# A change to a kernel

A Trainium2 kernel in raw Bass. Each change is traced through the code before it is run; then its result is given, and at the end why.

## The inputs

From the reference program:

~~~python
D_MODEL = 2048
BATCH = 1
SEQ = 256
DEPTH = 1
PLE_DIM = 256
ATTN_WIDTH = D_MODEL // 2
CONV_WIDTH = D_MODEL - ATTN_WIDTH
HEAD_DIM = 64
N_Q_HEADS = ATTN_WIDTH // HEAD_DIM
N_KV_HEADS = 4
GQA_GROUP = N_Q_HEADS // N_KV_HEADS
KV_WIDTH = N_KV_HEADS * HEAD_DIM
WINDOW = 128
BLOCK = 128
ROT_DIM = HEAD_DIM // 4
ROPE_THETA = 500000.0
CONV_K = 3
CONV_GROUPS = 16
EPS = 1e-6
NEG_INF = -1e30
SEG_WIDTHS = (ATTN_WIDTH, KV_WIDTH, KV_WIDTH, ATTN_WIDTH,
              CONV_WIDTH, CONV_WIDTH, CONV_WIDTH, CONV_WIDTH)
IN_WIDTH = sum(SEG_WIDTHS)
SPLITS = [int(v) for v in np.cumsum(SEG_WIDTHS)[:-1]]
RNN_WIDTH = D_MODEL
RNN_BLOCKS = 16
CONV_WIDTH_2 = 4
RG_C = 8.0
N_HEADS = 16
HEAD_DIM_2 = D_MODEL // N_HEADS
KV_RANK = 512
IDX_HEADS = 16
IDX_DIM = 64
TOPK_MAX = 256
Q_BLOCK = 128
PEER_HEADS = 8
PEER_KEYS = 128
PEER_EXPERTS = PEER_KEYS * PEER_KEYS
PEER_QDIM = 256
PEER_TOPK = 16
PEER_CHUNK = 128
IN_WIDTH_2 = sum(SPLITS_2)
_drawn_inputs = setup_inputs
def setup_inputs(seed=0):
    out = dict(first_inputs(seed))
    for name, value in second_inputs(seed + 1).items():
        if name != "x":
            out[name + "_2"] = value
    return out
def setup_inputs(seed=0):
    import zlib
    import numpy as np
    out = dict(_drawn_inputs(seed))
    spreads = {}
    factors = {'q_norm_gain': 8.0,
     'k_norm_gain': 7.057,
     'attn_sinks': 53.744,
     'ple_gate_norm_gain': 4.661,
     'b_ple_gate': 6.616,
     'ple_norm_gain': 2.919,
     'rg_ba_2': 19.215,
     'rg_bx_2': 11.25,
     'kv_norm_g_2': 3.786,
     'idx_ln_g_2': 2.86,
     'idx_ln_b_2': 4.422,
     'conv_b_2': 3.045,
     'norm_ffn_g_2': 3.527}
    for name, (base, spread) in spreads.items():
        noise = np.random.default_rng([zlib.crc32(name.encode()), seed]).standard_normal(out[name].shape)
        drawn = base * np.exp(spread * noise) if base else spread * noise
        out[name] = __import__('jax').numpy.asarray(drawn.astype(out[name].dtype))
    for name, factor in factors.items():
        out[name] = (out[name] * factor).astype(out[name].dtype)
    return out
~~~

## The kernel

This version passes the check below. Parts that the changes do not touch are left out, as marked.

~~~python
from contextlib import ExitStack, contextmanager
import numpy as np
import concourse.bass as bass
from concourse import mybir
F32 = mybir.dt.float32
F32R = mybir.dt.float32r
U32 = mybir.dt.uint32
ALU = mybir.AluOpType
ACT = mybir.ActivationFunctionType
X_AXIS = mybir.AxisListType.X
P = 128
S = 256
TT = S // P
D = 2048
KT = D // P
# ... lines 16 to 18 left out
NEG = -1e30
TAKEN = -3e38
QH, KVH, HD = 16, 4, 64
GROUP = QH // KVH
ATTN_W = QH * HD
KV_W = KVH * HD
QKVG_W = 2 * ATTN_W + 2 * KV_W
CONV_J = (D - ATTN_W) // P
# ... lines 27 to 72 left out
class Steps:
# ... lines 74 to 78 left out
    def wait(self):
        self.eng.wait_ge(self.sem, self.offset + self.n)
    @contextmanager
    def turns(self, i, per, count):
        base = self.n
        self.offset = i * per
        yield
        assert self.n - base == per, (self.n - base, per)
        self.offset = 0
        self.n = base + per * count
def build(nc, stream, x, p_t, rows, consts, params, rg_w, ukv, keys_t, out):
    ctx = ExitStack()
    with ctx:
# ... lines 92 to 99 left out
        act_hi = act2[:, :, 0, :]
        act_lo = act2[:, :, 1, :]
# ... lines 102 to 124 left out
        banks = [ctx.enter_context(nc.psum_tensor(f"bank{i}", [P, 512], F32)) for i in range(8)]
# ... lines 126 to 129 left out
        def c(name):
            return cst[:, CONST[name][0]:CONST[name][1]]
        def pa(name):
            return par[:, PARAM[name][0]:PARAM[name][1]]
        ident = c("ident")
# ... lines 135 to 138 left out
        ZT = at(12288, TT * QKVG_W).rearrange("p (t n) -> p t n", t=TT)
        ple_row = at(12288, D)
        gate_row = at(12288, D)
        MIXT = at(17408, KT * S).rearrange("p (k n) -> p k n", k=KT)
# ... lines 143 to 147 left out
        YM = at(26880, TT * ATTN_W).rearrange("p (t n) -> p t n", t=TT)
        SC = at(28928, GROUP * 2 * P)
        ET = at(29952, GROUP * 2 * P)
# ... lines 151 to 153 left out
        CC = at(31488, S)
        CU = at(31744, S + 4)
        CY = at(32004, S)
        CG = at(32260, S)
        CS = at(8192, S)
        CH = at(8448, S)
        CB = at(8704, S)
# ... lines 161 to 234 left out
        esum = stat[:, 76:80]
        esink = stat[:, 80:84]
        rec = stat[:, 84:88]
# ... lines 238 to 277 left out
        act_hi_ready = sem("act_hi_ready")
        act_lo_ready = sem("act_lo_ready")
# ... lines 280 to 290 left out
        conv_gate = sem("conv_gate")
        conv_gate_used = sem("conv_gate_used")
        low_ready = sem("low_ready")
        summed = sem("summed")
        conv_h_used = sem("conv_h_used")
        conv_b_used = sem("conv_b_used")
# ... lines 297 to 300 left out
        exps = sem("exps")
        probs_turned = sem("probs_turned")
        probs_kept = sem("probs_kept")
        mixed = sem("mixed")
        mix_used = sem("mix_used")
        ym_turned = sem("ym_turned")
# ... lines 307 to 388 left out
        def split_hi(act, pair, half, odd, first=False, units=(0, 1)):
            for u in units:
# ... lines 391 to 394 left out
                act.activation(w_hi[:, s, :], raw[:, s, :], ACT.Copy).then_inc(hi_ready, 1)
        def split_lo(dve, pair, half, odd, first=False, units=(0, 1)):
            for u in units:
# ... lines 398 to 401 left out
                dve.tensor_tensor(w_lo[:, s, :], raw[:, s, :], w_hi[:, s, :].bitcast(F32),
                                  ALU.subtract).then_inc(lo_ready, 1)
        def ahead(split, eng, part, i, per, k, units=(0, 1)):
            base = FIRST[part] + k + 2
            split(eng, i * per + base, i * (per // 2) + base // 2, base % 2, units=units)
        def pair_of(part, i, per, k):
            return i * per + (FIRST[part] + k)
        def columns_out(pe, pair, odd, out_ap, units=(0, 1), fills=None):
            for u in units:
                if fills and u == 1:
                    pe.wait_ge(act_lo_ready, fills * KT)
                s = unit_slot(odd, u)
                pe.wait_ge(lo_ready, 2 * pair + u + 1)
                for kk in range(8):
                    k = 8 * u + kk
                    hi = w_hi[:, s, kk * P:(kk + 1) * P]
                    lo = w_lo[:, s, kk * P:(kk + 1) * P]
                    pe.matmul(out_ap, hi, act_hi[:, k, :], start=(k == 0), stop=False)
# ... lines 420 to 425 stand in the diff
            for u in units:
                if fills and u == 1:
                    pe.wait_ge(act_lo_ready, fills * KT)
                s = unit_slot(odd, u)
                pe.wait_ge(hi_ready, 2 * pair + u + 1)
                for kk in range(8):
                    k = 8 * u + kk
                    pe.matmul(bank[:, :], w_hi[:, s, kk * P:(kk + 1) * P],
                              act2[:, k, :, :].rearrange("p a n -> p (a n)"), start=(k == 0), stop=False)
                if u and between:
                    between()
                pe.wait_ge(lo_ready, 2 * pair + u + 1)
                for kk in range(8):
                    k = 8 * u + kk
                    mm = pe.matmul(bank[:, 0:S], w_lo[:, s, kk * P:(kk + 1) * P], act_hi[:, k, :], start=False,
                                   stop=(k == KT - 1))
                mm.then_inc(unit_done, 1)
        def low_half(act, dest, bank):
            act.activation(dest, bank[:, S:2 * S], ACT.Copy).then_inc(low_ready, 1)
        def add_halves(dve, dest, bank, block):
            dve.wait_ge(low_ready, block + 1)
            dve.tensor_tensor(dest, dest, bank[:, 0:S], ALU.add).then_inc(summed, 1)
        def wait_summed(eng, block):
            eng.wait_ge(summed, block + (SUMMED_AT_START + 1))
        def tokens_out(pe, part, i, per, k0, outs, fills, acts=None, units=range(8)):
            high, low = acts or (act_hi, act_lo)
            for uu in units:
                if uu == 4 and fills:
                    pe.wait_ge(act_lo_ready, fills * KT)
                pair = pair_of(part, i, per, k0 + uu // 2)
                s = unit_slot((FIRST[part] + k0 + uu // 2) % 2, uu % 2)
                pe.wait_ge(lo_ready, 2 * pair + uu % 2 + 1)
                for kk in range(2):
                    k = 2 * uu + kk
                    hi = w_hi[:, s, kk * 512:(kk + 1) * 512]
                    lo = w_lo[:, s, kk * 512:(kk + 1) * 512]
                    for t in range(TT):
                        a_hi = high[:, k, t * P:(t + 1) * P]
                        a_lo = low[:, k, t * P:(t + 1) * P]
                        pe.matmul(outs[t], a_hi, hi, start=(k == 0), stop=False)
                        pe.matmul(outs[t], a_hi, lo, start=False, stop=False)
                        mm = pe.matmul(outs[t], a_lo, hi, start=False, stop=(k == KT - 1))
                mm.then_inc(unit_done, 1)
        primed = [y_made, z_saved, early_ready, scored, rg_done, logits_made, hot2, hot_used, conv_b_used,
                  conv_h_used, conv_gate_used, qi_scored, rel_used, xc_ready, th_used, gr_used, head_mixed, ps_made,
                  ps_used, act_ready, qkvg_taken_s, qkvg_taken_v, probs_kept, mix_used, added, gated, rel_ready,
# ... lines 472 to 474 left out
        def _(sp):
# ... lines 476 to 487 left out
            with sp.Fori(1, UNITS // SLOTS) as q:
# ... lines 489 to 504 left out
        def _(pool):
# ... lines 506 to 512 left out
            with pool.Fori(0, TT) as t:
                with pool.Fori(0, KVH) as g:
                    u = t * KVH + g
# ... lines 516 to 520 left out
            with pool.Fori(0, KT) as j:
                wait_summed(pool, block_of("rnn", j, 2, 0))
# ... lines 523 to 527 left out
            wait_summed(pool, block_of("rnn", KT - 1, 2, 1))
            with pool.Fori(0, H2) as h:
                pool.wait_ge(logits_made, h + 1)
                pool.tensor_copy(QS2, QT2[:, bass.ds(h, 1), :].rearrange("p o n -> p (o n)")).then_inc(q_staged, 1)
                for n in range(2):
                    wait_summed(pool, block_of("heads", h, 2, n))
# ... lines 534 to 560 left out
        def _(act):
# ... lines 562 to 576 left out
            def keep_hi(n, gain):
                for k in range(KT):
                    act.wait_ge(turned, n * KT + k + 1)
                    act.activation(act_hi[:, k, :], banks[k % 8][:, 0:S], ACT.Copy, scale=gain[:, k:k + 1])\
                       .then_inc(act_hi_ready, 1)
            def keep_hi_tiles(n, gain, high, b):
                for pair in range(2):
                    act.wait_ge(turned, n * KT + 4 * b + 2 * pair + 2)
                    for kk in range(2):
                        k = 4 * b + 2 * pair + kk
                        act.activation(high[:, k, :], banks[4 + 2 * (b % 2) + pair][:, kk * S:(kk + 1) * S], ACT.Copy,
                                       scale=gain[:, k:k + 1]).then_inc(act_hi_ready, 1)
            act.wait_ge(pt_ready, 16)
            act.activation(act_hi[:, 0:2, :], PT.rearrange("p (k n) -> p k n", k=2), ACT.Copy).then_inc(ple_taken, 1)
# ... lines 591 to 593 left out
            for cb in range(4):
                act.wait_ge(unit_done, cb + 1)
                act.activation(E[:, 0, cb * 512:(cb + 1) * 512], banks[2 * cb][:, :], ACT.Copy).then_inc(ple_taken, 1)
            ahead(split_hi, act, "ple", 0, 2, 0)
            act.wait_ge(const_ready, 32)
            keep_hi(0, pa("norm_gain"))
# ... lines 600 to 603 left out
            def take_qkvg(c_, i, per, k0, n):
# ... lines 605 to 608 left out
                act.activation(ZT[:, 0, bass.ds(c_ * 512, 512)], banks[2 * n][:, :], ACT.Copy)\
# ... lines 610 to 616 left out
            for t in range(TT):
                act.activation(XN[:, t, 0:1280], ZT[:, t, 0:1280], ACT.Square).then_inc(qk_squares, 1)
# ... lines 619 to 623 left out
            for k in range(8):
                act.activation(QT[:, k, :], banks[4 + k // 2][:, (k % 2) * S:(k % 2 + 1) * S], ACT.Copy).then_inc(qk_kept, 1)
# ... lines 626 to 628 left out
            act.activation(YM, ZT[:, :, 1536:2560], ACT.Tanh, scale=0.5).then_inc(silu_tanh, 1)
            with act.Fori(0, CONV_J) as j:
                ahead(split_hi, act, "conv", j, 4, 0)
                act.wait_ge(unit_done, 2 * pair_of("conv", j, 4, 0) + 2)
                act.wait_ge(conv_b_used, j + 1)
                low_half(act, CS, banks[0])
                wait_summed(act, block_of("conv", j, 4, 0))
                act.activation(CG, CS, ACT.Tanh, scale=0.5).then_inc(conv_gate, 1)
                act.wait_ge(sc_max, j + 1)
                for h in range(GROUP):
                    act.activation(SC[:, h * S:(h + 1) * S], SC[:, h * S:(h + 1) * S], ACT.Exp,
                                   bias=nm[:, h:h + 1], accum_out=esum[:, h:h + 1]).then_inc(exps, 1)
                act.activation(esink, dsink, ACT.Exp).then_inc(exps, 1)
                ahead(split_hi, act, "conv", j, 4, 1)
                act.wait_ge(unit_done, 2 * pair_of("conv", j, 4, 1) + 2)
                act.wait_ge(conv_h_used, j + 1)
                low_half(act, CC, banks[1])
                ahead(split_hi, act, "conv", j, 4, 2)
                act.wait_ge(unit_done, 2 * pair_of("conv", j, 4, 2) + 2)
                low_half(act, CH, banks[2])
                act.wait_ge(probs_turned, j + 1)
                act.activation(ET[:, 0:512], banks[6][:, :], ACT.Copy).then_inc(probs_kept, 1)
                act.activation(ET[:, 512:1024], banks[7][:, :], ACT.Copy).then_inc(probs_kept, 1)
                ahead(split_hi, act, "conv", j, 4, 3)
# ... lines 653 to 660 stand in the diff
                for t in range(TT):
                    cols = slice(b * 512, (b + 1) * 512)
                    act.activation(XN[:, t, cols], X[:, t, cols], ACT.Square,
                                   accum_out=ss4[:, 4 * t + b:4 * t + b + 1]).then_inc(squares, 1)
            def root_of_sums(i):
                act.wait_ge(mean_ready, i + 1)
                act.activation(std, ss, ACT.Sqrt).then_inc(std_ready, 1)
            def split_and_square(part, base, i):
                for k in range(16):
                    if k == 15 and part == "w_o":
                        warm_root()
                        block_squares(added, base, 3)
                        root_of_sums(i)
                    ahead(split_hi, act, part, 0, 8, k)
                    if part == "w_out" and k == 6:
                        act.wait_ge(softplus_ready, 1)
                        act.activation(sp_b, sp_a, ACT.Exp, scale=-1.0).then_inc(softplus_ready, 1)
                    if k >= 4 and k % 4 == 1:
                        if part == "w_out":
                            keep_hi_tiles(1, pa("gate_gain"), gate_in_hi, k // 4 - 1)
                        block_squares(added, base, k // 4 - 1)
            act.dma_start(gate_row, rows[1, :, :]).then_inc(row_ready, 16)
            split_and_square("w_out", 0, 2)
            warm_root()
            block_squares(added, 0, 3)
            for b in range(4):
                for k in range(4):
# ... lines 688 to 692 left out
                    if k == 1 and not b:
                        keep_hi_tiles(1, pa("gate_gain"), gate_in_hi, 3)
                        root_of_sums(2)
                    elif k == 1:
                        keep_hi_tiles(2, pa("mix_gain"), act_hi, b - 1)
# ... lines 698 to 700 left out
            for k in range(4):
                ahead(split_hi, act, "ckv", 0, 4, k)
                if k == 1:
                    keep_hi_tiles(2, pa("mix_gain"), act_hi, 3)
# ... lines 705 to 708 left out
            for t in range(TT):
                act.activation(CKV[:, t, :], banks[t][:, :], ACT.Copy, scale=rstd[:, t:t + 1]).then_inc(ckv_kept, 1)
            act.wait_ge(unit_done, 2 * pair_of("kiwi", 0, 2, 0) + 2)
            act.activation(KWT, banks[2][:, 0:S], ACT.Copy).then_inc(kwt_kept, 1)
            ahead(split_hi, act, "kiwi", 0, 2, 0)
            act.wait_ge(kw_turned, 1)
            for t in range(TT):
                act.activation(KW[:, t, 0:80], banks[3][:, t * P:t * P + 80], ACT.Copy, scale=rstd[:, t:t + 1])\
# ... lines 717 to 724 left out
            def index_queries(i, n):
# ... lines 726 to 729 left out
                act.activation(QIS[:, n % 2, :], banks[n % 2][:, 0:S], ACT.Copy).then_inc(qi_kept, 1)
# ... lines 731 to 741 left out
            act.activation(RSTD_ROW, banks[5][:, 0:S], ACT.Copy).then_inc(row_kept, 1)
            act.wait_ge(ki_turned, 1)
            act.activation(KIT, banks[2][:, 0:S], ACT.Copy).then_inc(ki_kept, 1)
            for k in range(RT):
                act.wait_ge(ckv_turned, 2 * (k // 2) + 2)
                act.activation(CKVT[:, k, :], banks[6 + k // 2][:, (k % 2) * S:(k % 2 + 1) * S], ACT.Copy,
                               scale=pa("kv_gain")[:, k:k + 1]).then_inc(ckvt_kept, 1)
            act.dma_start(UKV, ukv[0:1, :, :].rearrange("o p (k n) -> p (o k) n", n=P)).then_inc(ukv_ready, 16)
            with act.Fori(0, IH // 4 - 1) as i:
# ... lines 751 to 754 left out
            ahead(split_hi, act, "rnn", 0, 2, 0, units=(0,))
# ... lines 756 to 788 left out
            def head(h, first=False, last=False):
                act.wait_ge(k_made, h + 1)
                act.wait_ge(logits_made, h + 1)
                act.activation(KTS, banks[2][:, 0:S], ACT.Copy).then_inc(k_kept, 1)
# ... lines 793 to 804 left out
                for t in range(TT):
                    act.activation(LG[:, t, :], LG[:, t, :], ACT.Exp, bias=nm[:, t:t + 1],
                                   accum_out=esum[:, t:t + 1]).then_inc(p_exp, 1)
# ... lines 808 to 817 left out
                act.activation(PTS, banks[5][:, :], ACT.Copy).then_inc(p_kept, 1)
# ... lines 819 to 826 left out
            def copy_halves(dest, bank, pair, block, before):
                act.wait_ge(unit_done, 2 * pair + 2)
                act.wait_ge(pool_summed, block + (5 - before))
                act.activation(dest, bank[:, :], ACT.Copy).then_inc(copied, 1)
# ... lines 831 to 839 left out
            def router_turn(h, first=False):
                def keep_query(a):
                    copy_halves(QUERY_HALVES[:, a, :], banks[a], pair_of("wqu", h, 4, a), h * 4 + a, 4)
                def keep_scores(a):
                    act.wait_ge(ps_made[a], h + 2)
                    act.wait_ge(ps_used[a], h + 1)
                    act.activation(PS[:, a, :, :].rearrange("p t n -> p (t n)"), banks[4 + a][:, 0:S],
                                   ACT.Copy).then_inc(ps_kept[a], 1)
# ... lines 848 to 874 left out
            def save_decoded(i, n):
                wait_summed(act, block_of("u_decode", i, 2, n))
# ... lines 877 to 887 left out
            for a in range(3):
                act.wait_ge(picks_turned, 2 * a + 2)
                act.activation([first_index, second_index, gate_lo][a], banks[4 + a][:, 0:S], ACT.Copy).then_inc(slots_kept, 1)
            act.wait_ge(slots_kept, 3)
            act.activation(gate_hi.bitcast(F32R), gate_lo, ACT.Copy).then_inc(slots_kept, 1)
# ... lines 893 to 895 left out
            def save_gelu(i, n):
                wait_summed(act, block_of("u_gates", i, 2, n))
# ... lines 898 to 901 left out
            def gates_turn(i, first=False):
                for n in range(2):
# ... lines 904 to 906 left out
                    for half in range(2):
                        act.wait_ge(hot_used[2 * half + 1], i * 2 + n + 2)
                        act.activation(G[:, :, bass.ds(i * 8 + (4 * n + 2 * half), 2)],
                                       GATE_BANKS[n][half].rearrange("p (t a b) -> p a b t", t=2, a=2)[:, 1, :, :],
                                       ACT.Copy).then_inc(gate_low, 1)
# ... lines 912 to 921 left out
            def late_turn(i):
                for n in range(2):
# ... lines 924 to 930 left out
                    wait_summed(act, block_of("u_late", i, 2, n))
                    act.activation(GZ[:, n, :], GZ[:, n, :], ACT.Gelu).then_inc(gelu_ready[n], 1)
            def expert_hi(b, n, done):
                act.wait_ge(unit_done, done)
                act.activation(expert_hi_t[:, n, :], G[:, bass.ds(b, 1), :].rearrange("p o n -> p (o n)"), ACT.Copy)                   .then_inc(eh_ready, 1)
# ... lines 936 to 998 left out
        def _(dve):
# ... lines 1000 to 1004 left out
            def keep_lo(i, gain):
                for k in range(KT):
                    dve.wait_ge(act_hi_ready, i * KT + k + 1)
                    dve.scalar_tensor_tensor(out=act_lo[:, k, :], in0=banks[k % 8][:, 0:S], scalar=gain[:, k:k + 1],
                                             in1=act_hi[:, k, :].bitcast(F32), op0=ALU.mult, op1=ALU.subtract)\
                       .then_inc(act_lo_ready, 1)
            def root(i, sum_ap, n, std_ap, rstd_ap, squares_, mean_, std_sem, need):
# ... lines 1012 to 1014 left out
                dve.reciprocal(rstd_ap, std_ap).then_inc(rstd_ready, 1)
                dve.wait_ge(rstd_ready, i + 1 + i // 4)
            def keep_lo_tiles(i, gain, high, low, b):
                for pair in range(2):
                    dve.wait_ge(act_hi_ready, i * KT + 4 * b + 2 * pair + 2)
                    for kk in range(2):
                        k = 4 * b + 2 * pair + kk
                        dve.scalar_tensor_tensor(out=low[:, k, :],
                                                 in0=banks[4 + 2 * (b % 2) + pair][:, kk * S:(kk + 1) * S],
                                                 scalar=gain[:, k:k + 1], in1=high[:, k, :].bitcast(F32),
                                                 op0=ALU.mult, op1=ALU.subtract).then_inc(act_lo_ready, 1)
# ... lines 1026 to 1033 left out
            dve.tensor_tensor(act_lo[:, 0:2, :], PT.rearrange("p (k n) -> p k n", k=2),
                              act_hi[:, 0:2, :].bitcast(F32), ALU.subtract).then_inc(ple_done, 1)
            split_lo(dve, 0, 0, 0, first=True)
            split_lo(dve, 1, 0, 1, first=True)
# ... lines 1038 to 1048 left out
            ahead(split_lo, dve, "ple", 0, 2, 0)
            dve.wait_ge(const_ready, 32)
            keep_lo(0, pa("norm_gain"))
            ahead(split_lo, dve, "ple", 0, 2, 1)
# ... lines 1053 to 1055 left out
            for t in range(TT):
                ins = dve.scalar_tensor_tensor(out=E[:, t, :], in0=E[:, t, :], scalar=rstd[:, t:t + 1], in1=ple_row,
                                               op0=ALU.mult, op1=ALU.mult)
                if t == 0:
                    ahead(split_lo, dve, "qkvg", 0, 8, 0)
            ins.then_inc(e_normed, 1)
            def take_qkvg(c_, i, per, k0, n):
                for k in range(0 if c_ else 1, 4):
                    ahead(split_lo, dve, "qkvg", i, per, k0 + k)
                dve.wait_ge(unit_done, 2 * pair_of("qkvg", i, per, k0 + 3) + 2)
                dve.tensor_copy(ZT[:, 1, bass.ds(c_ * 512, 512)], banks[2 * n + 1][:, :])\
# ... lines 1067 to 1074 left out
            def more():
                ahead(split_lo, dve, "qkvg", 0, 8, next(lows))
            heads = QH + KVH
            step(dve.tensor_scalar(nsink, pa("sinks"), -1.0, None, ALU.mult))
            for t in range(TT):
                step(dve.tensor_copy(VP[:, 1 + t, :], ZT[:, t, 1280:1536]))
            dve.wait_ge(qk_squares, 2)
            for t in range(TT):
                step(dve.tensor_reduce(ss40[:, t * heads:(t + 1) * heads],
                                       XN[:, t, 0:1280].rearrange("p (h d) -> p h d", d=HD), X_AXIS, ALU.add))
            step.wait()
            dve.tensor_scalar(ss40, ss40, 1.0 / HD, EPS, ALU.mult, ALU.add).then_inc(qk_mean, 1)
            dve.wait_ge(qk_std, 1)
            step(dve.reciprocal(ss40, ss40))
            more()
            step.wait()
            zqk = [ZT[:, t, 0:1280].rearrange("p (h d) -> p h d", d=HD) for t in range(TT)]
            for t in range(TT):
                step(dve.tensor_tensor(zqk[t], zqk[t], ss40[:, t * heads:(t + 1) * heads].unsqueeze(2)
                                       .broadcast_to([P, heads, HD]), ALU.mult))
            more()
            step.wait()
            for t in range(TT):
                step(dve.tensor_tensor(zqk[t][:, 0:QH, :], zqk[t][:, 0:QH, :],
                                       pa("q_gain").unsqueeze(1).broadcast_to([P, QH, HD]), ALU.mult))
                step(dve.tensor_tensor(zqk[t][:, QH:heads, :], zqk[t][:, QH:heads, :],
                                       pa("k_gain").unsqueeze(1).broadcast_to([P, KVH, HD]), ALU.mult))
# ... lines 1102 to 1104 left out
            for t in range(TT):
                x1, x2 = zqk[t][:, :, 0:HALF], zqk[t][:, :, HALF:ROT]
                cos = c("cos")[:, t * HALF:(t + 1) * HALF].unsqueeze(1).broadcast_to([P, heads, HALF])
                sin = c("sin")[:, t * HALF:(t + 1) * HALF].unsqueeze(1).broadcast_to([P, heads, HALF])
# ... lines 1109 to 1113 left out
                step(dve.tensor_tensor(x1, rot[0], rot[1], ALU.subtract))
                step(dve.tensor_tensor(x2, rot[2], rot[3], ALU.add))
                step.wait()
            kd = KD.rearrange("p (t g r d) -> p t g r d", t=TT, g=KVH, r=2)
# ... lines 1118 to 1121 left out
            def keep_block(b, n):
                dve.wait_ge(unit_done, 2 * pair_of("qkvg", 0, 8, 4 * b + 3) + 2)
                dve.tensor_copy(ZT[:, 1, b * 512:(b + 1) * 512], banks[2 * n + 1][:, :]).then_inc(qkvg_taken_v[n], 1)
            more()
            keep_block(3, 1)
            for _ in range(4):
                more()
            keep_block(4, 0)
            dve.wait_ge(qk_turned, 24)
            for g in range(KVH):
                dve.tensor_copy(KTP[:, g, P:3 * P], banks[2 + g // 2][:, (g % 2) * S:(g % 2 + 1) * S])\
                   .then_inc(qk_kept, 1)
            dve.wait_ge(silu_tanh, 1)
            for t in range(TT):
# ... lines 1136 to 1142 stand in the diff
                        out=SC[:, b * 512:(b + 1) * 512].rearrange("p (h n) -> p h n", h=2),
                        in0=banks[4 + b][:, :].rearrange("p (h n) -> p h n", h=2), scalar=HD ** -0.5,
                        in1=band_t.unsqueeze(1).broadcast_to([P, 2, S]), op0=ALU.mult, op1=ALU.add))
                step.wait()
                step(dve.tensor_reduce(mx, SC.rearrange("p (h n) -> p h n", h=GROUP), X_AXIS, ALU.max))
                step.wait()
                step(dve.scalar_tensor_tensor(out=nm, in0=mx, scalar=-1.0, in1=nsink[:, bass.ds(g * GROUP, GROUP)],
# ... lines 1150 to 1207 stand in the diff
            def softplus():
                lam = pa("lam")
                step(dve.tensor_scalar(sp_c, lam, -1.0, None, ALU.mult))
                step.wait()
                dve.tensor_tensor(sp_a, lam, sp_c, ALU.max).then_inc(softplus_ready, 1)
                step(dve.tensor_scalar(nba, pa("ba"), -1.0, None, ALU.mult))
                step(dve.tensor_scalar(hbx, pa("bx"), 0.5, None, ALU.mult))
                dve.wait_ge(softplus_ready, 2)
                step(dve.tensor_scalar(sp_c, sp_b, 2.0, None, ALU.add))
                step.wait()
                step(dve.reciprocal(sp_c, sp_c))
                step.wait()
                step(dve.tensor_tensor(sp_b, sp_b, sp_c, ALU.mult))
# ... lines 1221 to 1237 left out
            def add_blocks(part, first_banks=(0, 2)):
                for b in range(4):
                    n = b % 2
                    for k in range(3):
                        ahead(split_lo, dve, part, 0, 8, 4 * b + k)
                        if part == "w_out" and b and k == 1:
                            keep_lo_tiles(2, pa("gate_gain"), gate_in_hi, gate_in_lo, b - 1)
                        if part == "w_out" and (b, k) == (1, 2):
# ... lines 1246 to 1250 left out
                    if b < 3 or part == "w_out":
                        ahead(split_lo, dve, part, 0, 8, 4 * b + 3)
            add_blocks("w_out")
# ... lines 1254 to 1256 left out
            for b in range(4):
                n = b % 2
                for k in range(3):
                    ahead(split_lo, dve, "gate", 0, 8, 4 * b + k)
                    if k == 1 and not b:
                        keep_lo_tiles(2, pa("gate_gain"), gate_in_hi, gate_in_lo, 3)
                        norm_rows(2)
                    elif k == 1:
                        keep_lo_tiles(3, pa("mix_gain"), act_hi, act_lo, b - 1)
# ... lines 1266 to 1270 left out
                ahead(split_lo, dve, "gate", 0, 8, 4 * b + 3)
# ... lines 1272 to 1283 left out
            for k in range(4):
                ahead(split_lo, dve, "ckv", 0, 4, k)
                if k == 1:
                    keep_lo_tiles(3, pa("mix_gain"), act_hi, act_lo, 3)
# ... lines 1288 to 1290 left out
                    for t in range(TT):
                        step(dve.tensor_scalar(RSTD_DIAG[:, t, :], ident, rstd[:, t:t + 1], None, ALU.mult))
                    step.wait()
                    dve.sem_inc(rstd_ready, 1)
            for k in range(2):
                ahead(split_lo, dve, "kiwi", 0, 2, k)
# ... lines 1297 to 1303 left out
            step(dve.tensor_tensor(kc, ki, mx[:, 0:2].unsqueeze(2).broadcast_to([P, TT, ID]), ALU.subtract))
# ... lines 1305 to 1358 left out
            def rnn_gates(j):
# ... lines 1360 to 1362 left out
                dve.reciprocal(RI[:, 0:S], RI[:, 0:S]).then_inc(r_ready, 1)
# ... lines 1364 to 1415 left out
            def finish_head(h):
# ... lines 1417 to 1428 left out
                dve.scalar_tensor_tensor(out=low, in0=YH, scalar=0.5, in1=high.bitcast(F32), op0=ALU.mult,
                                         op1=ALU.subtract).then_inc(head_mixed, 1)
# ... lines 1431 to 1609 left out
            def expert_lo(b, n, need):
                dve.wait_ge(eh_ready, need)
                dve.tensor_tensor(expert_lo_t[:, n, :], G[:, bass.ds(b, 1), :].rearrange("p o n -> p (o n)"),
                                  expert_hi_t[:, n, :].bitcast(F32), ALU.subtract).then_inc(el_ready, 1)
# ... lines 1614 to 1650 left out
            def final_reciprocal(t):
                dve.wait_ge(fin_std, t + 1)
                dve.reciprocal(rstd[:, t:t + 1], std[:, t:t + 1]).then_inc(fin_rstd, 1)
# ... lines 1654 to 1676 left out
        def _(pe):
            def turn_rows(n, fill):
                for k in range(KT):
                    if k % 4 == 0:
                        pe.wait_ge(normed, 4 * n + k // 4 + 1)
                    if k >= 8:
                        pe.wait_ge(act_lo_ready, fill * KT + k - 7)
                    for t in range(TT):
                        ins = pe.transpose(banks[k % 8][:, t * P:(t + 1) * P], XN[:, t, k * P:(k + 1) * P], ident)
                    ins.then_inc(turned, 1)
                pe.wait_ge(act_lo_ready, fill * KT + 10)
            def turn_block(turn, b, taken):
                pe.wait_ge(taken[b % 2], b // 2 * 2 + 3)
                if 4 * turn + b >= 2:
                    pe.wait_ge(act_lo_ready, 2 * KT + 4 * (4 * turn + b - 1))
                for k in range(4 * b, 4 * b + 4):
                    for t in range(TT):
                        off = (k % 2) * S + t * P
                        ins = pe.transpose(banks[4 + 2 * (b % 2) + k % 4 // 2][:, off:off + P],
                                           X[:, t, k * P:(k + 1) * P], ident)
                    ins.then_inc(turned, 1)
            pe.wait_ge(ple_done, 1)
            for cb in range(4):
                pe.wait_ge(lo_ready, cb + 1)
                for kk in range(2):
                    hi = w_hi[:, cb, kk * 512:(kk + 1) * 512]
                    lo = w_lo[:, cb, kk * 512:(kk + 1) * 512]
                    for t in range(TT):
                        o = banks[2 * cb + t][:, :]
                        a_hi = act_hi[:, kk, t * P:(t + 1) * P]
                        a_lo = act_lo[:, kk, t * P:(t + 1) * P]
# ... lines 1708 to 1714 left out
            with pe.Fori(0, 2) as i:
                for n in range(2):
                    pe.wait_ge(qkvg_taken_s[n], i + 1)
                    pe.wait_ge(qkvg_taken_v[n], i + 1)
                    tokens_out(pe, "qkvg", i, 8, 4 * n, [banks[2 * n][:, :], banks[2 * n + 1][:, :]], 1)
            pe.wait_ge(qkvg_taken_s[0], 3)
            pe.wait_ge(qkvg_taken_v[0], 3)
            tokens_out(pe, "qkvg", 0, 8, 16, [banks[0][:, :], banks[1][:, :]], 1)
            pe.wait_ge(qk_ready, 1)
            for k in range(8):
                for t in range(TT):
                    pe.transpose(banks[4 + k // 2][:, (k % 2) * S + t * P:(k % 2) * S + (t + 1) * P],
                                 ZT[:, t, k * P:(k + 1) * P], ident).then_inc(qk_turned, 1)
            pe.wait_ge(qkvg_taken_s[1], 3)
            pe.wait_ge(qkvg_taken_v[1], 3)
            for g in range(KVH):
                for t in range(TT):
                    off = (t * KVH + g) * P
                    pe.transpose(banks[2 + g // 2][:, (g % 2) * S + t * P:(g % 2) * S + (t + 1) * P],
                                 KD[:, off:off + P], ident).then_inc(qk_turned, 1)
            def conv_pair(j, n):
                wait_summed(pe, block_of("conv", j, 4, n - 4))
                halves_out(pe, pair_of("conv", j, 4, n), n % 2, banks[n])
# ... lines 1738 to 1740 left out
            with pe.Fori(0, TT) as t:
                with pe.Fori(0, KVH) as g:
                    j = t * KVH + g
                    conv_pair(j, 0)
                    pe.wait_ge(staged, j * 2 + 2)
                    pe.wait_ge(mix_used, j + 1)
                    pe.wait_ge(qk_kept, 12)
                    for h in range(GROUP):
                        lo = (h % 2) * HD
                        ins = pe.matmul(banks[4 + h % 2][:, (h // 2) * S:(h // 2 + 1) * S],
                                        QST[lo:lo + HD, h // 2, :], KST[lo:lo + HD, :], start=True, stop=True)
# ... lines 1752 to 1754 left out
                    pe.wait_ge(exps, j * 5 + 4)
                    pe.wait_ge(probs_kept, j * 2 + 1)
                    for kb in range(2):
                        for h in range(GROUP):
                            ins = pe.transpose(banks[6 + kb][:, h * P:(h + 1) * P],
                                               SC[:, h * S + kb * P:h * S + (kb + 1) * P], ident)
                    ins.then_inc(probs_turned, 1)
                    conv_pair(j, 3)
                    pe.wait_ge(probs_kept, j * 2 + 3)
                    for h in range(GROUP):
                        for kb in range(2):
                            ins = pe.matmul(banks[4][:, order[h] * HD:(order[h] + 1) * HD],
                                            ET[:, kb * 512 + h * P:kb * 512 + (h + 1) * P],
# ... lines 1768 to 1780 stand in the diff
                        pe.wait_ge(taken[n], i * 2 + base + 1)
                        tokens_out(pe, part, i, 8, 4 * n, [banks[2 * n][:, :], banks[2 * n + 1][:, :]], fills)
# ... lines 1783 to 1789 stand in the diff
                tokens_out(pe, "w_out", 0, 8, 4 * b, outs, 0, units=range(4, 8))
            pe.wait_ge(act_lo_ready, 2 * KT + 12)
            for b in range(4):
                outs = [banks[2 * (b % 2)][:, :], banks[2 * (b % 2) + 1][:, :]]
                acts = (gate_in_hi, gate_in_lo)
                pe.wait_ge(gated[b % 2], b // 2 * 2 + 1)
                if b < 2:
                    pe.wait_ge(added[b % 2], 5)
                tokens_out(pe, "gate", 0, 8, 4 * b, outs, 0, acts, range(4))
                if b:
                    turn_block(1, b - 1, gated)
                else:
                    turn_block(0, 3, added)
                tokens_out(pe, "gate", 0, 8, 4 * b, outs, 0, acts, range(4, 6))
                pe.wait_ge(act_lo_ready, 3 * KT)
                tokens_out(pe, "gate", 0, 8, 4 * b, outs, 0, acts, range(6, 8))
            outs = [banks[0][:, :], banks[1][:, :]]
            pe.wait_ge(gated[0], 5)
            pe.wait_ge(act_lo_ready, 3 * KT + 12)
            tokens_out(pe, "ckv", 0, 4, 0, outs, 0, units=range(4))
            turn_block(1, 3, gated)
            tokens_out(pe, "ckv", 0, 4, 0, outs, 0, units=range(4, 6))
            pe.wait_ge(act_lo_ready, 4 * KT)
            tokens_out(pe, "ckv", 0, 4, 0, outs, 0, units=range(6, 8))
            pe.wait_ge(gated[1], 5)
            columns_out(pe, pair_of("kiwi", 0, 2, 0), 0, banks[2][:, 0:S])
            for u in range(2):
                pe.wait_ge(lo_ready, 2 * pair_of("kiwi", 0, 2, 1) + u + 1)
                pe.matmul(banks[7][:, 0:2], w_hi[:, 2 + u, 0:P], act_hi[:, 0, 0:2], start=True, stop=True)\
# ... lines 1819 to 1828 left out
            def index_queries(i, n, units=(0, 1)):
                columns_out(pe, pair_of("qi", i, 2, n), n % 2, banks[n % 2][:, 0:S], units=units)
            pe.wait_ge(ckv_kept, 2)
            index_queries(0, 0, units=(0,))
            pe.wait_ge(kwt_kept, 1)
            for t in range(TT):
                ins = pe.transpose(banks[3][:, t * P:(t + 1) * P], KWT[:, t * P:(t + 1) * P], ident)
# ... lines 1836 to 1840 left out
            index_queries(0, 0, units=(1,))
            index_queries(0, 1)
            pe.wait_ge(ki_ready, 1)
            for t in range(TT):
                ins = pe.transpose(banks[2][:, t * P:(t + 1) * P], KID[:, t, :], ident)
            ins.then_inc(ki_turned, 1)
            pe.wait_ge(ckv_normed, 2)
            for k in range(RT):
                for t in range(TT):
                    ins = pe.transpose(banks[6 + k // 2][:, (k % 2) * S + t * P:(k % 2) * S + (t + 1) * P],
                                       CKV[:, t, k * P:(k + 1) * P], ident)
# ... lines 1852 to 1854 left out
            with pe.Fori(0, IH // 4 - 1) as i:
# ... lines 1856 to 1866 left out
            def rnn_inputs(j):
                wait_summed(pe, block_of("rnn", j, 2, 0 - 2))
                halves_out(pe, pair_of("rnn", j, 2, 0), 0, banks[0])
            def rnn_queries(j):
                wait_summed(pe, block_of("rnn", j, 2, 1 - 2))
# ... lines 1872 to 1907 left out
            def one_head(h, first=False, last=False):
                wait_summed(pe, block_of("heads", h, 2, 0 - 2))
# ... lines 1910 to 1919 left out
                wait_summed(pe, block_of("heads", h, 2, 1 - 2))
# ... lines 1921 to 1946 left out
            wait_summed(pe, block_of("heads", H2 - 1, 2, 1))
# ... lines 1948 to 1968 left out
            def decode_turn(i):
                for n in range(2):
                    wait_summed(pe, block_of("u_decode", i, 2, n - 2))
# ... lines 1972 to 1976 left out
            for a in range(3):
                pe.wait_ge(picks_ready, a + 1)
                for t in range(TT):
                    pe.transpose(banks[4 + a][:, t * P:(t + 1) * P],
                                 PICKT[:, a, t, :, :].rearrange("p h k -> p (h k)"),
                                 ident).then_inc(picks_turned, 1)
# ... lines 1983 to 1995 left out
            with pe.Fori(0, LATE // 2) as i:
                for n in range(2):
                    wait_summed(pe, block_of("u_late", i, 2, n - 2))
                    halves_out(pe, pair_of("u_late", i, 2, n), n, banks[2 + n])
            def expert(i, n, first=False):
# ... lines 2001 to 2004 left out
                for u in range(2):
                    if first and u == 1:
                        wait_summed(pe, block_of("u_late", LATE // 2 - 1, 2, 1))
# ... lines 2008 to 2084 left out
def _constants():
# ... lines 2086 to 2089 left out
    band = [np.where(inside & (j >= P), 0, NEG), np.where(inside, 0, NEG)]
# ... lines 2091 to 2096 left out
def _parameters(i):
# ... lines 2098 to 2100 left out
    cw = i["conv_w"][0].reshape(3, CONV_J, P).transpose(2, 1, 0).reshape(P, -1)
# ... lines 2102 to 2134 left out
~~~

## The check

Each version is built for the chip and then run in the instruction-level simulator with its race detector on. The run must end, and the outputs must be finite and agree with the reference within bounds. A version can fail by a data race, a semaphore race, a deadlock, NaN or inf, wrong values, a read of memory that it has not written, or a refusal by the build. The simulator fills memory that was never written with NaN and refuses most reads of bytes that still belong to an earlier tile.

## Change 1, to the kernel above

~~~diff
--- before.py
+++ after.py
@@ -420,6 +420,8 @@
                     pe.matmul(out_ap, hi, act_lo[:, k, :], start=False, stop=False)
                     mm = pe.matmul(out_ap, lo, act_hi[:, k, :], start=False, stop=(k == KT - 1))
                 mm.then_inc(unit_done, 1)
+        def ym_chunk(k):
+            return banks[(0, 1, 2, 5, 6, 7, 4, 4)[k]][:, (k == 7) * S:(k == 7) * S + S]
         def block_of(part, i, per, k):
             return i * per + (HALVED[part] + k)
         def halves_out(pe, pair, odd, bank, units=(0, 1), between=None, fills=None):
@@ -653,8 +655,9 @@
                 act.wait_ge(unit_done, 2 * pair_of("conv", j, 4, 3) + 2)
                 low_half(act, CB, banks[3])
             for k in range(8):
-                act.wait_ge(ym_turned, k + 1)
-                act.activation(act_hi[:, k, :], banks[k][:, 0:S], ACT.Copy).then_inc(act_hi_ready, 1)
+                act.wait_ge(ym_turned, k + 1 if k < 6 else 8)
+                act.activation(act_hi[:, k, :], ym_chunk(k), ACT.Copy).then_inc(act_hi_ready, 1)
+            act.wait_ge(conv_b_used, CONV_J + 1)
             act.activation(act_hi[:, 8:16, :], MIXT[:, 8:16, :], ACT.Copy).then_inc(act_hi_ready, 8)
             def block_squares(taken, base, b):
                 act.wait_ge(taken[b % 2], base + b // 2 * 2 + 3)
@@ -1136,7 +1139,8 @@
                 step(dve.scalar_tensor_tensor(out=ZT[:, t, 1536:2560], in0=YM[:, t, :], scalar=1.0,
                                               in1=ZT[:, t, 1536:2560], op0=ALU.add, op1=ALU.mult))
             step.wait()
-            def att_scores(u, g):
+            def att_scores(t, u, g):
+                band_t = c("band")[:, t * S:(t + 1) * S]
                 dve.wait_ge(scored, u + 2)
                 for b in range(2):
                     step(dve.scalar_tensor_tensor(
@@ -1150,58 +1154,71 @@
                                               op0=ALU.mult, op1=ALU.min))
                 step.wait()
                 dve.tensor_tensor(dsink, nm, nsink[:, bass.ds(g * GROUP, GROUP)], ALU.subtract).then_inc(sc_max, 1)
+            def conv_front(t, j, g):
+                cw = pa("conv_w")
+                ahead(split_lo, dve, "conv", j, 4, 0)
+                add_halves(dve, CS, banks[0], block_of("conv", j, 4, 0))
+                att_scores(t, j, g)
+                dve.wait_ge(conv_gate, j + 1)
+                dve.scalar_tensor_tensor(out=CG, in0=CG, scalar=1.0, in1=CS, op0=ALU.add,
+                                         op1=ALU.mult).then_inc(conv_gate_used, 1)
+                dve.wait_ge(exps, j * 5 + 5)
+                step(dve.tensor_tensor(rec, esum, esink, ALU.add))
+                step.wait()
+                step(dve.reciprocal(rec, rec))
+                ahead(split_lo, dve, "conv", j, 4, 1)
+                ahead(split_lo, dve, "conv", j, 4, 2)
+                add_halves(dve, CC, banks[1], block_of("conv", j, 4, 1))
+                add_halves(dve, CH, banks[2], block_of("conv", j, 4, 2))
+                wait_summed(dve, block_of("conv", j, 4, 2))
+                dve.tensor_tensor(CU[:, 2:2 + S], CC, CH, ALU.mult).then_inc(conv_h_used, 1)
+                dve.wait_ge(conv_h_used, j + 2)
+                step(dve.tensor_scalar(CY, CU[:, 0:S], cw[:, bass.ds(j * 3, 1)], None, ALU.mult))
+                step.wait()
+                for tap in range(1, 3):
+                    step(dve.scalar_tensor_tensor(out=CY, in0=CU[:, tap:tap + S],
+                                                  scalar=cw[:, bass.ds(j * 3 + tap, 1)], in1=CY,
+                                                  op0=ALU.mult, op1=ALU.add))
+                    step.wait()
+            def conv_tail(j):
+                add_halves(dve, CB, banks[3], block_of("conv", j, 4, 3))
+                wait_summed(dve, block_of("conv", j, 4, 3))
+                step(dve.tensor_tensor(CY, CY, CB, ALU.mult))
+                step.wait()
+                dve.wait_ge(conv_gate_used, j + 2)
+                dve.scalar_tensor_tensor(out=MIXT[:, bass.ds(j + 8, 1), :].rearrange("p o n -> p (o n)"),
+                                         in0=CY, scalar=0.5, in1=CG, op0=ALU.mult, op1=ALU.mult)\
+                   .then_inc(conv_b_used, 1)
+            def mix_out(t, j, g):
+                dve.wait_ge(mixed, j + 1)
+                step(dve.tensor_tensor(ET[:, 0:S].rearrange("p (b a d) -> p b a d", b=2, a=2),
+                                       banks[4][:, 0:S].rearrange("p (b a d) -> p b a d", b=2, a=2),
+                                       rec.rearrange("p (a b) -> p b a", a=2).unsqueeze(3)
+                                       .broadcast_to([P, 2, 2, HD]), ALU.mult))
+                step.wait()
+                dve.scalar_tensor_tensor(out=YM[:, t, bass.ds(g * S, S)], in0=ET[:, 0:S], scalar=0.5,
+                                         in1=ZT[:, t, bass.ds(g * S + 1536, S)], op0=ALU.mult,
+                                         op1=ALU.mult).then_inc(mix_used, 1)
             for t in range(TT):
-                band_t = c("band")[:, t * S:(t + 1) * S]
-                with dve.Fori(0, KVH) as g:
+                with dve.Fori(0, KVH - t // (TT - 1)) as g:
                     j = g + t * KVH
-                    with step.turns(g, 11, KVH):
-                        cw = pa("conv_w")
-                        ahead(split_lo, dve, "conv", j, 4, 0)
-                        add_halves(dve, CS, banks[0], block_of("conv", j, 4, 0))
-                        att_scores(j, g)
-                        dve.wait_ge(conv_gate, j + 1)
-                        dve.scalar_tensor_tensor(out=CG, in0=CG, scalar=1.0, in1=CS, op0=ALU.add,
-                                                 op1=ALU.mult).then_inc(conv_gate_used, 1)
-                        dve.wait_ge(exps, j * 5 + 5)
-                        step(dve.tensor_tensor(rec, esum, esink, ALU.add))
-                        step.wait()
-                        step(dve.reciprocal(rec, rec))
-                        ahead(split_lo, dve, "conv", j, 4, 1)
-                        ahead(split_lo, dve, "conv", j, 4, 2)
-                        add_halves(dve, CC, banks[1], block_of("conv", j, 4, 1))
-                        add_halves(dve, CH, banks[2], block_of("conv", j, 4, 2))
-                        wait_summed(dve, block_of("conv", j, 4, 2))
-                        dve.tensor_tensor(CU[:, 2:2 + S], CC, CH, ALU.mult).then_inc(conv_h_used, 1)
-                        dve.wait_ge(conv_h_used, j + 2)
-                        step(dve.tensor_scalar(CY, CU[:, 0:S], cw[:, bass.ds(j * 3, 1)], None, ALU.mult))
-                        step.wait()
-                        for tap in range(1, 3):
-                            step(dve.scalar_tensor_tensor(out=CY, in0=CU[:, tap:tap + S],
-                                                          scalar=cw[:, bass.ds(j * 3 + tap, 1)], in1=CY,
-                                                          op0=ALU.mult, op1=ALU.add))
-                            step.wait()
+                    with step.turns(g, 11, KVH - t // (TT - 1)):
+                        conv_front(t, j, g)
                         ahead(split_lo, dve, "conv", j, 4, 3)
-                        add_halves(dve, CB, banks[3], block_of("conv", j, 4, 3))
-                        wait_summed(dve, block_of("conv", j, 4, 3))
-                        step(dve.tensor_tensor(CY, CY, CB, ALU.mult))
-                        step.wait()
-                        dve.wait_ge(conv_gate_used, j + 2)
-                        dve.scalar_tensor_tensor(out=MIXT[:, bass.ds(j + 8, 1), :].rearrange("p o n -> p (o n)"),
-                                                 in0=CY, scalar=0.5, in1=CG, op0=ALU.mult, op1=ALU.mult)\
-                           .then_inc(conv_b_used, 1)
-                        dve.wait_ge(mixed, j + 1)
-                        step(dve.tensor_tensor(ET[:, 0:S].rearrange("p (b a d) -> p b a d", b=2, a=2),
-                                               banks[4][:, 0:S].rearrange("p (b a d) -> p b a d", b=2, a=2),
-                                               rec.rearrange("p (a b) -> p b a", a=2).unsqueeze(3)
-                                               .broadcast_to([P, 2, 2, HD]), ALU.mult))
-                        step.wait()
-                        dve.scalar_tensor_tensor(out=YM[:, t, bass.ds(g * S, S)], in0=ET[:, 0:S], scalar=0.5,
-                                                 in1=ZT[:, t, bass.ds(g * S + 1536, S)], op0=ALU.mult,
-                                                 op1=ALU.mult).then_inc(mix_used, 1)
-            for k in range(8):
-                dve.wait_ge(act_hi_ready, KT + k + 1)
-                dve.tensor_tensor(act_lo[:, k, :], banks[k][:, 0:S], act_hi[:, k, :].bitcast(F32), ALU.subtract)\
-                   .then_inc(act_lo_ready, 1)
+                        conv_tail(j)
+                        mix_out(t, j, g)
+            def ym_lo(chunks):
+                for k in chunks:
+                    dve.wait_ge(act_hi_ready, KT + (k + 1 if k < 6 else 8))
+                    dve.tensor_tensor(act_lo[:, k, :], ym_chunk(k), act_hi[:, k, :].bitcast(F32), ALU.subtract)\
+                       .then_inc(act_lo_ready, 1)
+            conv_front(TT - 1, CONV_J - 1, KVH - 1)
+            ahead(split_lo, dve, "conv", CONV_J - 1, 4, 3, units=(0,))
+            mix_out(TT - 1, CONV_J - 1, KVH - 1)
+            ym_lo(range(4))
+            conv_tail(CONV_J - 1)
+            ym_lo(range(4, 8))
+            ahead(split_lo, dve, "conv", CONV_J - 1, 4, 3, units=(1,))
             dve.wait_ge(act_hi_ready, 2 * KT)
             dve.tensor_tensor(act_lo[:, 8:16, :], MIXT[:, 8:16, :], act_hi[:, 8:16, :].bitcast(F32), ALU.subtract)\
                .then_inc(act_lo_ready, 8)
@@ -1768,13 +1785,12 @@
                                             VP[:, bass.ds(t + kb, 1), bass.ds(g * HD, HD)]
                                             .rearrange("p o n -> p (o n)"), start=(kb == 0), stop=(kb == 1))
                     ins.then_inc(mixed, 1)
-            pe.wait_ge(mix_used, CONV_J + 1)
-            pe.wait_ge(conv_b_used, CONV_J + 1)
+            wait_summed(pe, block_of("conv", CONV_J - 1, 4, 2))
             for k in range(8):
+                pe.wait_ge(mix_used, CONV_J if k < 6 else CONV_J + 1)
                 for t in range(TT):
-                    ins = pe.transpose(banks[k][:, t * P:(t + 1) * P], YM[:, t, k * P:(k + 1) * P], ident)
+                    ins = pe.transpose(ym_chunk(k)[:, t * P:(t + 1) * P], YM[:, t, k * P:(k + 1) * P], ident)
                 ins.then_inc(ym_turned, 1)
-            pe.wait_ge(act_lo_ready, KT + 8)
             def blocks_out(part, taken, base, fills):
                 with pe.Fori(0, 2) as i:
                     for n in range(2):
@@ -1783,7 +1799,10 @@
             for b in range(4):
                 outs = [banks[2 * (b % 2)][:, :], banks[2 * (b % 2) + 1][:, :]]
                 pe.wait_ge(added[b % 2], b // 2 * 2 + 1)
-                tokens_out(pe, "w_out", 0, 8, 4 * b, outs, 0, units=range(4))
+                for uu in range(4):
+                    if not b:
+                        pe.wait_ge(act_lo_ready, KT + 2 * uu + 2)
+                    tokens_out(pe, "w_out", 0, 8, 4 * b, outs, 0, units=(uu,))
                 if b:
                     turn_block(0, b - 1, added)
                 pe.wait_ge(act_lo_ready, 2 * KT)
~~~

### Trace

1. The diff, hunk by hunk.
- Hunk 1: new `ym_chunk(k)`, mapping k=0..5 to banks 0, 1, 2, 5, 6, 7 (columns 0:256), k=6 to bank 4 columns 0:256, k=7 to bank 4 columns 256:512.
- Hunk 2 (ScalarE): copies read `ym_chunk(k)`; chunks 6 and 7 need `ym_turned` 8; `conv_b_used >= 9` is added before the MIXT copy.
- Hunks 3 and 4 (VectorE): `band_t` moves into `att_scores`; the body splits into `conv_front`, `conv_tail`, `mix_out`; trip j=7 is peeled and interleaved with `ym_lo`; the last `split_lo` is divided by unit.
- Hunk 5 (PE): `mix_used >= 9`, `conv_b_used >= 9` and `act_lo_ready >= KT + 8` go; `wait_summed(conv, 7, 2)` and a `mix_used` wait per chunk come in.
- Hunk 6 (PE): block 0 of `w_out` waits on `act_lo_ready >= KT + 2*uu + 2` per unit.

2. Semaphore meanings. `primed` lists `mix_used`, `conv_b_used` and `probs_kept`; the wait `pe.wait_ge(mix_used, j + 1)` at j=0 fits a start of 1. So `mix_used >= 8` means `mix_out` of j=0..6 finished, and 9 includes j=7. The step count: `KVH - t // (TT - 1)` is 4 for t=0 and 3 for t=1. Steps per trip are 2+1+1 in `att_scores`, 2 for `rec`, 3 for CY, 1 in `conv_tail`, 1 in `mix_out`: 11, matching `turns`. The peeled trip runs with offset 0 and `n = base + 33`. The counts agree.

3. YM data. Chunk k is columns 128k, written by group g = k//2. Chunks 0..5 come from g=0..2, that is j=0..2 and 4..6, all covered by `mix_used >= 8`. Chunks 6 and 7 need j=3 and j=7, covered by 9.

4. Banks 0, 1, 2. Can a transpose overwrite an unread conv result? `wait_summed(pe, block_of("conv", 7, 4, 2))` follows `add_halves` of CH, issued on VectorE after those of CS and CC; the Trainium skill (PSUM — Partial Sum Buffer) calls that queue strict FIFO and says matmuls complete in program order. Each `add_halves` waits on `low_ready`, so ScalarE's `low_half` reads are finished too. Bank 3 is no longer used for YM, so `conv_tail(7)` may run late.

5. Bank 5. Its last reader is `att_scores` for j=7, with `step.wait()` after it, earlier in `conv_front` than the CH sum. PE also passed `exps >= 39`, which follows `sc_max`. Ordered twice over.

6. Banks 6 and 7. ScalarE copies them to ET with `probs_kept`. PE waits `probs_kept >= j*2 + 3` = 17, both copies of j=7, before the mix matmuls, which precede the transposes.

7. Bank 4. `mix_out(7)` reads `banks[4][:, 0:S]`, does `step.wait()`, then raises `mix_used` to 9; PE waits for 9 before k=6. Both chunks share the bank: ScalarE waits `ym_turned >= 8`, so both transposes are done before either read. VectorE waits `act_hi_ready >= KT + 8` = 24 for k=6 and 7, so both ScalarE reads are over. No two engines meet in the bank.

8. Overwrite of `act_hi` and `act_lo` slices 0..7. The conv matmuls read them. ScalarE waits `unit_done >= 2*pair_of("conv", 7, 4, 3) + 2` before its copies, and `ym_lo` waits on those copies. The `act_hi_ready` count is 16 after `keep_hi(0)`, then 17..24, then +8 to 32; thresholds `KT + k + 1` (24 for k=6 and 7) match.

9. MIXT. Slice 15 is written by `conv_tail(7)` with `conv_b_used` reaching 9. PE's old wait is gone, and ScalarE's new `act.wait_ge(conv_b_used, CONV_J + 1)` takes its place before reading `MIXT[:, 8:16, :]`.

10. Is there a cycle from delaying `split_lo` unit 1? `ahead(..., 7, 4, 3)` prepares pair FIRST+28+5, the second pair after the 32 conv pairs, hence `w_out` pair 1; unit 0 serves uu=2 and unit 1 serves uu=3. PE's `conv_pair(7, 3)` needs the pair split by `ahead(7, 4, 1)`, inside `conv_front`. Run order: VectorE `conv_front(7)`; `split_lo` unit 0 needs ScalarE's `split_hi`, issued after the ET copies, which need only `probs_turned`; its slot waits are in left-out lines. `mix_out(7)` needs `mixed >= 8`, which PE gives after `conv_pair(7, 3)`. `ym_lo(0..3)` needs `act_hi_ready` 17..20: ScalarE does `low_half(CB)`, then waits `ym_turned`, which PE raises after `summed` block 2 and `mix_used`. `conv_tail(7)` needs `low_ready` for CB, already given. `ym_lo(4..7)` needs 24, reached once PE has 9. Unit 1 follows, `lo_ready` increments stay in order, and uu=3 waits for it by `lo_ready >= 2*pair + 2`. ScalarE's MIXT copy needs `conv_tail(7)`, which does not depend on it. No cycle appears.

11. `w_out` block 0 writes `outs` = banks 0 and 1 from uu=0. Wait: `act_lo_ready >= 18`, that is `ym_lo` of k=0 and 1, the last readers of banks 0 and 1. uu=0 reads `act_hi`/`act_lo` k=0,1; uu=1 waits 20 for k=2,3; uu=2 waits 22; uu=3 waits 24 for k=6,7. Each low half is written after its high half. The accumulation in banks 0 and 1 starts at k=0 with `start=True`, and no other PE write enters these banks, since all transposes precede it.

12. Bank 3 reuse. Block 1 writes banks 2 and 3 with `start=True`. Its last old reader is `add_halves(dve, CB, banks[3])` in `conv_tail(7)`, whose old guard `conv_b_used >= 9` on PE is removed. PE has passed `act_lo_ready >= 24` and then `2 * KT`. `ym_lo(4..7)` comes after `conv_tail`, which holds `wait_summed` on that very add. The count 32 also comes through `act_hi_ready >= 32`, after `conv_b_used >= 9`. Banks 4 and 5 in `turn_block(0, 0)` follow the same count of 32.

13. Swapped order of `mix_out(7)` before `conv_tail(7)`. They share no buffer: ET, `rec`, YM against CB, CY, CG, MIXT. `rec` is written by `step(dve.reciprocal(rec, rec))` and covered by the later `step.wait()` calls in the CY taps. CB is written by ScalarE for j=7 after its wait `conv_b_used >= j + 1` = 8 at the trip's start. The last CY tap ends in `step.wait()`.

14. Semaphore thresholds. `ym_turned` has one producer, `act_hi_ready` one, `act_lo_ready` one, `mix_used` one besides its start of 1 from `primed`, each incrementing in queue order, so every new threshold names one instruction. `mix_used >= 8` can be passed at 8 or 9, both by the same stream.

15. Operands. Peeled calls pass integers to `bass.ds`, as `take_qkvg` does with `c_`; `g * GROUP` = 12, `j * 3` = 21, `g * S + 1536` = 2304 with 256 columns ends at 2560, inside ZT's row. `(k == 7) * S` gives 0 or 256. Each `ym_lo` has one PSUM input, on VectorE.

16. Weighing. No fault was found in the printed lines. The riskiest new accesses are PE's transposes into bank 4 while `mix_out(7)` may still read it, closed by `pe.wait_ge(mix_used, CONV_J + 1)` for k ≥ 6, and the early `w_out` writes to banks 0 and 1, closed by `act_lo_ready >= KT + 2`. The remaining doubt lies in the left-out waits inside `split_lo` and `split_hi`. The forecast is a pass.

Verdict before the run: it passes the check (chance of passing: 80 in 100).

### Result

The version passed the check. It also gave the right result on a Trainium2 chip.

## Why change 1 passed

A near version failed with a data race:

~~~text
PsumBankConflict: PSUM bank conflict (core 0): DVE READ(bank4) and the earlier Activation READ(bank4) both use PSUM bank 4, partitions 0-31, and nothing orders them: the earlier instruction is Activation instruction #261 and engine DVE is only synchronized with Activation instructions through #260.
Prior Instruction I-738 : ACT Activation wait:S[ym_turned]>=8 out=[dt.float32r@act2_set+3584:[[8192, 128], [1, 256]]] in=[dt.float32@bank4_set+256:[[512, 128], [1, 256]], 0, 1, 0] func=ActivationFunctionType.Copy  update:S[act_hi_ready]++1
[cut]
~~~

From that version to this one:

~~~diff
--- before.py
+++ after.py
@@ -1210,5 +1210,5 @@
             def ym_lo(chunks):
                 for k in chunks:
-                    dve.wait_ge(act_hi_ready, KT + k + 1)
+                    dve.wait_ge(act_hi_ready, KT + (k + 1 if k < 6 else 8))
                     dve.tensor_tensor(act_lo[:, k, :], ym_chunk(k), act_hi[:, k, :].bitcast(F32), ALU.subtract)\
                        .then_inc(act_lo_ready, 1)
~~~

The tightest spot is bank 4, which `ym_chunk` gives to two chunks: k=6 in columns 0:256 and k=7 in columns 256:512. ScalarE copies both, then VectorE reads both again in `ym_lo`.

The rule is in the Trainium skill (PSUM — Partial Sum Buffer): two engines on one bank × quadrant at once collide, reads against reads and disjoint columns included. The message agrees with it.

The line that holds is `dve.wait_ge(act_hi_ready, KT + (k + 1 if k < 6 else 8))`. `act_hi_ready` is 16 after `keep_hi(0, ...)`, and ScalarE's copies raise it to 17..24. A wait for 24 puts both VectorE reads after both ScalarE reads.

The near version waits `KT + k + 1`, which is 23 for k=6, so only ScalarE's chunk 6 copy is covered. The message names the chunk 7 copy: I-738 reads `bank4_set+256` and writes `act2_set+3584` (7 × 512). It is Activation #261, with DVE synchronized only through #260. The DVE read is `ym_lo` at k=6, the only k at which the two versions' waits differ (23 against 24). A chip run of that version: not run; by the skill page such an overlap raises an error and mostly gives wrong reads.

PE's writes into bank 4 are ordered by `mix_used` reaching `CONV_J + 1` = 9, and ScalarE's reads by `ym_turned` reaching 8.

The trace in hindsight. Step 7 decided it: it found both chunks in bank 4 and the wait for 24, the line the near version lacks.

Step 15 is unsupported in "Peeled calls pass integers to `bass.ds`, as `take_qkvg` does with `c_`": the calls of `take_qkvg` are left out, so this was a guess; the build accepting the kernel settles the legality.

Step 2 inferred start values of 1 from `primed`, whose setting lines are left out. Step 10 rested on the left-out waits in `split_hi` and `split_lo`. The run ended without race or deadlock, and the chip result was right, which settles both doubts for these runs. Step 16 named the PE transposes into bank 4 and the early `w_out` writes as riskiest, though the shown fault was the read-against-read pair.

To carry over. When a change packs two chunks into one PSUM bank × quadrant and two engines each read them, check that each read by one engine is ordered against each read of that bank × quadrant by the other, not only against the read of its own columns, for instance by making the second engine's first read wait for the first engine's last.
